# A change to a kernel

A Trainium2 kernel in raw Bass. Each change is traced through the code before it is run; then its result is given, and at the end why.

## The inputs

From the reference program:

~~~python
D_MODEL = 1024
BATCH = 1
SEQ = 256
DEPTH = 1
N_META = 16
BLOCK = 128
WINDOW = 128
ATTN_PAD = BLOCK - N_META
ATTN_WIDTH = D_MODEL // 2
HEAD_DIM = 64
N_Q_HEADS = ATTN_WIDTH // HEAD_DIM
N_KV_HEADS = 2
GQA = N_Q_HEADS // N_KV_HEADS
KV_WIDTH = N_KV_HEADS * HEAD_DIM
SSM_WIDTH = D_MODEL - ATTN_WIDTH
SSM_CH = 16
SSM_GROUPS = SSM_WIDTH // SSM_CH
SSM_STATE = 64
DT_MIN = 0.001
DT_MAX = 0.1
IN_WIDTH = ATTN_WIDTH + 2 * KV_WIDTH + SSM_WIDTH
PEER_HEADS = 8
PEER_N_KEYS = 128
PEER_EXPERTS = PEER_N_KEYS * PEER_N_KEYS
PEER_TOPK = 16
PEER_DK = 256
PEER_HALF = PEER_DK // 2
PEER_CHUNK = 256
NORM_EPS = 1e-6
MASK_VALUE = -1e30
DEPTH_2 = 2
A_HEADS = D_MODEL // (2 * HEAD_DIM)
B_HEADS = D_MODEL // (4 * HEAD_DIM)
C_HEADS = D_MODEL // (2 * HEAD_DIM)
D_HEADS = D_MODEL // (2 * HEAD_DIM)
D_KV_HEADS = D_HEADS // 4
A_W = A_HEADS * HEAD_DIM
B_W = B_HEADS * 2 * HEAD_DIM
C_W = C_HEADS * HEAD_DIM
D_W = D_HEADS * HEAD_DIM
D_KV_W = D_KV_HEADS * HEAD_DIM
MOBA_TOPK = 3
def setup_inputs(seed=0):
    out = dict(first_inputs(seed))
    for name, value in second_inputs(seed + 1).items():
        if name != "x":
            out[name + "_2"] = value
    return out
def setup_inputs(seed=0):
    import zlib
    import numpy as np
    out = dict(_drawn_inputs(seed))
    spreads = {}
    factors = {'q_norm_g': 3.518,
     'k_norm_g': 3.047,
     'attn_sinks': 38.056,
     'ssm_a_re': 8.0,
     'ssm_glu_b': 5.324,
     'attn_out_g': 3.241,
     'ssm_out_g': 3.164,
     'norm2_g': 3.062,
     'qkn_e_2': 6.618,
     'lam_e_2': 3.998,
     'subln_e_2': 4.211,
     'ln_o_2': 3.708,
     'qkn_o_2': 8.0,
     'phi_pe_2': 7.138}
    for name, (base, spread) in spreads.items():
        noise = np.random.default_rng([zlib.crc32(name.encode()), seed]).standard_normal(out[name].shape)
        drawn = base * np.exp(spread * noise) if base else spread * noise
        out[name] = jnp.asarray(drawn.astype(out[name].dtype))
    for name, factor in factors.items():
        out[name] = (out[name] * factor).astype(out[name].dtype)
    return out
~~~

## The kernel

This version passes the check below. Parts that the changes do not touch are left out, as marked.

~~~python
from contextlib import ExitStack
import numpy as np
import concourse.bass as bass
from concourse import mybir
ALU = mybir.AluOpType
ACT = mybir.ActivationFunctionType
AX = mybir.AxisListType
F32 = mybir.dt.float32
U32 = mybir.dt.uint32
P = 128
D = 1024
KT = D // P
# ... lines 13 to 29 left out
NKEY = 128
# ... lines 31 to 37 left out
for _name, _w in (("norm1", KT), ("mix", KT), ("ln_e", KT), ("ln_o", KT), ("norm2", KT), ("qn", 1), ("kn", 1),
# ... lines 39 to 61 left out
class Weights:
    def __init__(self, nc, core, ring, dram):
# ... lines 64 to 66 left out
        self.next = 0
        self.done_with = {}
    def free(self, i, sem, value):
        self.done_with[i] = (sem, value)
    def pump(self, sync):
        while self.next < len(LOADS) and (self.next < RING or self.next - RING in self.done_with):
            i = self.next
            m, c, n = LOADS[i]
            if i >= RING:
                sync.wait_ge(*self.done_with[i - RING])
            src = self.dram[m].rearrange("(k p) n -> p k n", p=P)
            sync.dma_start(self.ring[:, i % RING, 0:src.shape[1], 0:n],
                           src[:, :, c:c + n]).then_inc(self.loaded[i % RING], 16)
            self.next += 1
    def wait(self, pe, i):
        pe.wait_ge(self.loaded[i % RING], 16 * (i // RING + 1))
    def at(self, i, k, a, b):
        return self.ring[:, i % RING, k, a:b]
class Signal:
    def __init__(self, sem):
        self.sem, self.total = sem, 0
class Span:
    def __init__(self, signal):
        self.of, self.base = signal, signal.total
    def add(self, n=1):
        self.of.total += n
        return self.of.sem, n
    def at(self, n):
        return self.of.sem, self.base + n
class Chain:
    def __init__(self, eng, sem):
        self.eng, self.sem, self.n = eng, sem, 0
    def step(self, ins):
        self.mark(ins)
        self.wait()
    def mark(self, ins):
        self.n += 1
        ins.then_inc(*self.sem.add())
    def wait(self, behind=0):
        if self.n > behind:
            self.eng.wait_ge(*self.sem.at(self.n - behind))
def bc(ap, n):
    return ap.unsqueeze(2).to_broadcast([ap.shape[0], ap.shape[1], n])
def bm(ap, n):
    return ap.unsqueeze(1).to_broadcast([ap.shape[0], n, ap.shape[1]])
class Room:
    def __init__(self, nc, at, end):
        self.nc, self.start, self.at, self.end = nc, at, at, end
    def sb(self, name, shape, dt=F32):
        size = -(-int(np.prod(shape[1:])) * 4 // 32) * 32
        assert self.at + size <= self.end, (name, self.at + size - self.end)
        a = self.nc.alloc_sbuf_tensor_at(name, shape, dt, offset=self.at)
        self.at += size
        return a
class Tensors:
    def __init__(self, nc, core):
        self.nc, self.core, self.signals = nc, core, {}
        self.pe, self.dve, self.act, self.pool, self.sp = nc.tensor, nc.vector, nc.scalar, nc.gpsimd, nc.sync
    def sem(self, name):
        if name not in self.signals:
            self.signals[name] = Signal(self.core.enter_context(self.nc.semaphore(name)))
        return Span(self.signals[name])
    def col(self, name):
        return self.cols[:, slice(*COLS[name])]
    def row(self, name):
        return self.rows[:, slice(*ROWS[name])]
class Stage:
    def __init__(self, t, name):
        self.t, self.name = t, name
    def sb(self, name, shape, dt=F32):
        return self.t.room.sb(f"{self.name}_{name}", shape, dt)
    def sem(self, name):
        return self.t.sem(name)
    def __enter__(self):
        self.mark = self.t.room.at
        return self
    def __exit__(self, *a):
        self.t.room.at = self.mark
def steps(*programs):
    live = list(programs)
# ... lines 147 to 152 stand in the diff
        owed += per
        while owed >= 1.0:
            next(other, None)
            owed -= 1.0
        yield
def one_by_one(*stages):
    for stage in stages:
        yield from stage()
def paced(*stages):
    for stage, rate in stages:
        lane, owed, live = stage(), 0.0, True
        while live:
            owed += rate
            while owed >= 1.0 and live:
                owed -= 1.0
                live = next(lane, lane) is not lane
            yield
def run(lane):
    for _ in lane:
        pass
def norm1(t, T):
    turned, placed, rooted, normed = (t.sem(x) for x in ("n_turned", "n_placed", "n_rooted", "n_normed"))
    rows, c0 = (META, 0) if T == 2 else (P, META + T * P)
    x = t.xm[:, :] if T == 2 else t.X[:, T, :]
    xn = t.xmn[:, :] if T == 2 else t.HN[:, T, :]
    banks = ((t.PS[0], t.PS[1]), (t.PS[3], t.PS[4]), (t.PS[2],))[T]
    per = KT // len(banks)
    def act():
        t.act.wait_ge(t.constants, 32)
        t.act.wait_ge(t.tokens[T], 16)
        t.ach.step(t.act.activation(xn, x, ACT.Square, accum_out=t.ssq[0:rows, T:T + 1]))
        t.act.activation(t.root[0:rows, T:T + 1], t.ssq[0:rows, T:T + 1], ACT.Sqrt, bias=t.col("eps")[0:rows],
                         scale=1.0 / D).then_inc(*rooted.add())
        yield
        t.act.wait_ge(*normed.at(1))
        t.act.activation(xn, x, ACT.Copy, scale=t.rstd[0:rows, T:T + 1]).then_inc(*normed.add())
        yield
    def pe():
        yield
        t.pe.wait_ge(*normed.at(2))
        for h, bank in enumerate(banks):
            for k in range(per):
                ins = t.pe.transpose(bank[:, k * rows:(k + 1) * rows], xn[:, (per * h + k) * P:(per * h + k + 1) * P],
                                     t.ident[0:rows, 0:rows])
            ins.then_inc(*turned.add())
        yield
    def dve():
        t.dve.wait_ge(*rooted.at(1))
        t.dve.reciprocal(t.rstd[0:rows, T:T + 1], t.root[0:rows, T:T + 1]).then_inc(*normed.add())
        yield
        yield
        for h, bank in enumerate(banks):
            t.dve.wait_ge(*turned.at(h + 1))
            t.dve.tensor_tensor(t.XT[:, per * h:per * h + per, c0:c0 + rows],
                                bank[:, 0:per * rows].rearrange("p (k m) -> p k m", k=per),
                                bc(t.col("norm1")[:, per * h:per * h + per], rows), ALU.mult).then_inc(*placed.add())
        t.placed1[T] = placed.at(len(banks))
        yield
    return steps(act(), dve(), pe())
def project_u(t):
    summed, copied = t.sem("u_summed"), t.sem("u_copied")
    banks = (t.PS[5], t.PS[0], t.PS[1], t.PS[2])
    t.u_ready = copied
    def pe():
        for T in range(3):
            t.pe.wait_ge(*t.placed1[T])
        t.w.wait(t.pe, 0)
        for a in range(4):
            for k in range(KT):
                ins = t.pe.matmul(banks[a][:, 0:TOK], t.w.at(0, k, a * P, (a + 1) * P), t.XT[:, k, :], start=k == 0,
                                  stop=k == KT - 1)
                if k == KT // 2 - 1:
                    yield
            ins.then_inc(*summed.add())
            if a == 3:
                t.w.free(0, *summed.at(4))
            yield
    def act():
        for a in range(4):
            yield
            t.act.wait_ge(*summed.at(a + 1))
            t.act.activation(t.uT[:, a, :], banks[a][:, 0:TOK], ACT.Copy).then_inc(*copied.add())
            yield
    return steps(pe(), act())
def project_qkv(t, T):
    summed, copied = t.sem("qkv_summed"), t.sem("qkv_copied")
    c0 = META + T * P
    qb = t.PS[3] if T == 0 else t.PS[1]
    def pe():
        t.w.wait(t.pe, 1)
        t.pe.wait_ge(*t.u_ready.at(4))
        if T == 1:
            t.pe.wait_ge(*t.qkv_ready[0])
        for k in range(KT):
            ins = t.pe.matmul(t.PS[0][:, 0:256], t.XT[:, k, c0:c0 + P], t.w.at(1, k, 0, 256), start=k == 0,
                              stop=k == KT - 1)
            if k == KT // 2 - 1:
                yield
        ins.then_inc(*summed.add())
        if T == 0:
            yield
            for k in range(KT):
                ins = t.pe.matmul(t.PS[1][0:META, 0:256], t.XT[:, k, 0:META], t.w.at(1, k, 0, 256), start=k == 0,
                                  stop=k == KT - 1)
                if k == KT // 2 - 1:
# ... lines 258 to 281 left out
        for _ in range(4):
# ... lines 283 to 288 left out
    return steps(pe(), act())
def head_norm1(t, T):
    squared, rooted, normed, turned, placed = (
        t.sem(x) for x in ("h_squared", "h_rooted", "h_normed", "h_turned", "h_placed"))
    hd = lambda a: a.rearrange("p (h d) -> p h d", d=DH)
    n = 2 if T == 0 else 1
    def act():
# ... lines 296 to 301 left out
        t.act.wait_ge(*normed.at(1))
        t.act.activation(t.hrt[:, 0:10], t.hss[:, 0:10], ACT.Sqrt, bias=t.col("eps"),
                         scale=1.0 / DH).then_inc(*rooted.add())
        if T == 0:
            t.act.wait_ge(*normed.at(2))
            t.act.activation(t.hrt[0:META, 10:12], t.hss[0:META, 10:12], ACT.Sqrt, bias=t.col("eps")[0:META],
                             scale=1.0 / DH).then_inc(*rooted.add())
        yield
    def dve():
        yield
        t.dve.wait_ge(*squared.at(1))
        t.dve.tensor_reduce(t.hss[:, 0:10], hd(t.hsq[:, :]), AX.X, ALU.add).then_inc(*normed.add())
        if T == 0:
            t.dve.wait_ge(*squared.at(2))
            t.dve.tensor_reduce(t.hss[0:META, 10:12], hd(t.hsqm[:, :]), AX.X, ALU.add).then_inc(*normed.add())
        yield
        t.dve.wait_ge(*rooted.at(n))
# ... lines 319 to 322 left out
        t.dve.tensor_tensor(hd(t.qx[:, :]), hd(t.qn[:, T, :]), bc(t.hrs[:, 0:8], DH), ALU.mult).then_inc(*normed.add())
        for x in range(2):
            ins = t.dve.tensor_tensor(t.kx[:, :, x, :], hd(t.kv[:, T, 0:P]), bc(t.hrs[:, 8:10], DH), ALU.mult)
        ins.then_inc(*normed.add())
        if T == 0:
            for x in range(2):
                ins = t.dve.tensor_tensor(t.kxm[:, :, x, :], hd(t.kvm[:, 0:P]), bc(t.hrs[0:META, 10:12], DH), ALU.mult)
            ins.then_inc(*normed.add())
# ... lines 331 to 344 left out
    def pe():
# ... lines 346 to 349 left out
        t.pe.wait_ge(*normed.at(n + 1))
# ... lines 351 to 355 left out
        t.pe.wait_ge(*normed.at(n + 2))
        for g in range(2):
            ins = t.pe.transpose(t.PS[3][:, g * P:(g + 1) * P], t.kx[:, g].rearrange("p x d -> p (x d)"), t.ident[:, :])
        if T == 0:
            t.pe.wait_ge(*normed.at(n + 3))
# ... lines 361 to 365 left out
    return steps(act(), dve(), pe())
def attention1(t, T):
    scored, least, expd, sunk, turned, placed, mixed, written = (
        t.sem(x) for x in ("a_scored", "a_least", "a_expd", "a_sunk", "a_turned", "a_placed", "a_mixed", "a_written"))
# ... lines 370 to 465 left out
    return steps(pe(), dve(), act())
def mix_attention(t, T):
    rooted, turned, placed, summed, added = (
        t.sem(x) for x in ("m_rooted", "m_turned", "m_placed", "m_summed", "m_added"))
    f = load_of("w_out", T)
    banks = (t.PS[3], t.PS[2])
    def pe():
        t.pe.wait_ge(*t.attn_ready[T])
        t.pe.wait_ge(*t.heads_ready[1])
        for a in range(4):
            ins = t.pe.transpose(t.PS[2][:, a * P:(a + 1) * P], t.attn[T][:, a * P:(a + 1) * P], t.ident[:, :])
        ins.then_inc(*turned.add())
        yield
        yield
        for c in range(2):
            t.pe.wait_ge(*placed.at(1))
            t.w.wait(t.pe, f + c)
            for k in range(4):
                ins = t.pe.matmul(banks[c][:, :], t.mT[:, k, :], t.w.at(f + c, k, 0, 512), start=k == 0, stop=k == 3)
            ins.then_inc(*summed.add())
            yield
    def act():
        t.act.wait_ge(*t.attn_ready[T])
        t.ach.step(t.act.activation(t.zs[:, :, :].rearrange("p a m -> p (a m)"), t.attn[T][:, :], ACT.Square,
                                    accum_out=t.ssq[:, 3:4]))
        t.act.activation(t.root[:, 3:4], t.ssq[:, 3:4], ACT.Sqrt, bias=t.col("eps"),
                         scale=1.0 / 512).then_inc(*rooted.add())
        yield
    def dve():
        yield
        t.dve.wait_ge(*turned.at(1))
        t.dve.tensor_tensor(t.mT[:, :, :], t.PS[2][:, :].rearrange("p (a m) -> p a m", a=4),
                            bc(t.col("mix")[:, 0:4], P), ALU.mult).then_inc(*placed.add())
        t.dve.wait_ge(*rooted.at(1))
        t.dch.step(t.dve.reciprocal(t.rstd[:, 3:4], t.root[:, 3:4]))
        yield
        yield
        for c in range(2):
            t.dve.wait_ge(*summed.at(c + 1))
            t.dve.scalar_tensor_tensor(t.X[:, T, c * 512:(c + 1) * 512], banks[c][:, :], t.rstd[:, 3:4],
                                       t.X[:, T, c * 512:(c + 1) * 512], ALU.mult, ALU.add).then_inc(*added.add())
            yield
        t.half_added[T] = added.at(2)
    return steps(pe(), act(), dve())
def tables(t, W=SPAN + 1):
# ... lines 511 to 513 left out
    dts, turns, sines, folded = (t.sem(x) for x in ("t_dts", "t_turns", "t_sines", "t_folded"))
# ... lines 515 to 519 left out
        for _ in range(4):
# ... lines 521 to 580 left out
    return steps(act(), dve())
def ssm(t, T):
# ... lines 583 to 588 left out
    driven, rotated, scanned, back, read, kept, geld, gated, sigd, closed = (
        t.sem(x) for x in ("s_driven", "s_rotated", "s_scanned", "s_back", "s_read", "s_kept", "s_geld",
# ... lines 591 to 689 left out
        for _ in range(4):
# ... lines 691 to 734 left out
    return steps(pe(), dve(), pool(), act())
def close_mixer(t, T):
    squared, summed, rooted, added, turned, placed, normed = (
        t.sem(x) for x in ("c_squared", "c_summed", "c_rooted", "c_added", "c_turned", "c_placed", "c_normed"))
# ... lines 739 to 762 left out
    def act():
# ... lines 764 to 767 left out
        t.act.activation(t.root[:, 4:5], t.PS[6][:, 0:1], ACT.Sqrt, bias=t.col("eps"),
                         scale=1.0 / 512).then_inc(*rooted.add())
# ... lines 770 to 773 left out
        t.act.activation(t.root[:, 5:6], t.ssq[:, 5:6], ACT.Sqrt, bias=t.col("eps"),
                         scale=1.0 / D).then_inc(*rooted.add())
        yield
    def dve():
        yield
        t.dve.wait_ge(*t.half_added[T])
        t.dve.wait_ge(*rooted.at(1))
# ... lines 781 to 793 left out
        t.dve.wait_ge(*rooted.at(2))
        t.dve.wait_ge(*added.at(2))
        t.dve.reciprocal(t.rstd[:, 5 + T:6 + T], t.root[:, 5:6]).then_inc(*normed.add())
        t.dve.wait_ge(*normed.at(1))
        t.dve.scalar_tensor_tensor(t.HN[:, T, :], t.X[:, T, :], t.rstd[:, 5 + T:6 + T], t.row("norm2"), ALU.mult,
                                   ALU.mult).then_inc(*normed.add())
        t.rstd_ready[T], t.tokens_normed[T] = normed.at(1), normed.at(2)
        yield
    return steps(pe(), act(), dve())
def query(t, T):
    queried, qcopied, turned, placed, scored = (
        t.sem(x) for x in ("q_queried", "q_copied", "q_turned", "q_placed", "q_scored"))
# ... lines 806 to 809 left out
    def pe():
# ... lines 811 to 843 left out
        yield from project(0)
        yield from score(0)
        yield from project(1)
        for u in range(1, NQ):
            if u + 1 < NQ:
                yield from project(u + 1)
            yield from score(u)
    def act():
# ... lines 852 to 877 left out
        yield from wait_for(0)
# ... lines 879 to 883 left out
        yield from wait_for(1)
        for u in range(1, NQ):
            copy(u)
            if u + 1 < NQ:
                yield from wait_for(u + 1)
# ... lines 889 to 893 left out
    return steps(pe(), act())
class Peer:
    NI, RD, G = QT * PH, 3, 2
    def __init__(self, t, room, rows, slots):
# ... lines 898 to 908 left out
        self.expd, self.dotted, self.geld, self.acted, self.diagd, self.spent, self.total = (
            t.sem(x) for x in ("expd", "dotted", "geld", "acted", "diagd", "spent", "total"))
        self.chosen = t.chosen = t.sem("chosen")
        self.landed = [t.sem(f"rows_landed{i}") for i in range(slots)]
    def slot(self, n):
        return self.rows[:, n % self.slots, :]
    def top16(self, vals, inds, x, rest):
# ... lines 916 to 918 left out
        ch.step(dve.match_replace(rest, vals[:, 0:8], x, -3.0e38))
        ch.step(dve.max(vals[:, 8:16], rest))
        ch.step(dve.max_index(inds[:, 8:16], vals[:, 8:16], rest))
    def best_keys(self, it, side):
        t = self.t
        T, h = divmod(it, PH)
        t.dve.wait_ge(*t.head_scored[T].at(h + 1 if h < 2 else h // 2 + 2))
        rest = self.pairs[:, 1].rearrange("p a b -> p (a b)")[:, 0:NKEY]
        self.top16(self.v[:, side, :], self.iu[:, side, :], t.S[:, 2 * h + side, :], rest)
# ... lines 928 to 1047 left out
    def begin(self):
        for it in range(2):
            for part in range(4):
                self.choose(it, part)
            if it == 0:
                self.weigh(0)
            yield
def norm_transpose(nc, core, name, t, src, gain, groups, weights, meta=None, first=None):
# ... lines 1056 to 1061 left out
    with Stage(t, name) as s:
# ... lines 1063 to 1067 left out
        summed, mean, root, normed, turned, placed, vchain, achain = (
            s.sem(x) for x in ("summed", "mean", "root", "normed", "turned", "placed", "vchain", "achain"))
        with nc.Block(no_gpsimd_drain=True) as block:
# ... lines 1071 to 1088 left out
            def _(dve):
# ... lines 1090 to 1102 left out
                for n, (a, rows, _, i) in enumerate(parts):
                    if groups:
# ... lines 1105 to 1110 left out
                        for g in range(G):
                            ins = dve.tensor_scalar(xn[0:rows, i, g * w:(g + 1) * w], a[:, g * w:(g + 1) * w],
                                                    rstd[0:rows, i * G + g:i * G + g + 1], None, ALU.mult)
                            ins.then_inc(*normed.add())
# ... lines 1115 to 1118 left out
            def _(pe):
                for n, (a, rows, _, i) in enumerate(parts):
                    if groups:
                        pe.wait_ge(*normed.at(G * (n + 1)))
# ... lines 1123 to 1132 left out
class HeadNorms:
    def __init__(self, s, groups):
        self.groups = groups
        self.offs = [0]
        for a, _ in groups:
# ... lines 1138 to 1140 left out
        self.squared, self.mean, self.root = s.sem("h_squared"), s.sem("h_mean"), s.sem("h_root")
        self.steps = s.sem("h_steps")
# ... lines 1143 to 1155 left out
    def vector(self, dve, first, end):
        if self.chain is None:
            self.chain = Chain(dve, self.steps)
# ... lines 1159 to 1171 left out
def project(nc, core, name, t, jobs, weights, loads=(), ahead=None, norms=(), spans=None):
    with Stage(t, name) as s:
        summed, out_v, out_a, landed = (s.sem(x) for x in ("summed", "out_v", "out_a", "landed"))
# ... lines 1175 to 1237 left out
def head_norm(nc, core, name, t, parts, weights, ready=()):
    with Stage(t, name) as s:
# ... lines 1240 to 1246 left out
        squared, mean, root, normed, turned, placed, vchain = (
            s.sem(x) for x in ("squared", "mean", "root", "normed", "turned", "placed", "vchain"))
# ... lines 1249 to 1254 left out
        with nc.Block(no_gpsimd_drain=True) as block:
# ... lines 1256 to 1273 left out
            def _(dve):
# ... lines 1275 to 1285 left out
                def scale(n):
# ... lines 1287 to 1298 left out
                    dve.sem_inc(*normed.add())
# ... lines 1300 to 1315 left out
            def _(pe):
                nd = 0
                for i, (n, heads, _, _, _) in enumerate(turns):
                    rows = parts[n][0].shape[0]
                    pe.wait_ge(*normed.at(n + 1))
# ... lines 1321 to 1328 left out
def attention(nc, core, name, t, units, outs, weights, bias, sinks=None, twice=None):
    NU = len(units)
    R = 3
    with Stage(t, name) as s:
# ... lines 1333 to 1341 left out
        scored, least, expd, sunk, counted, turned, placed, mixed, written, vch = (
            s.sem(x) for x in ("scored", "least", "expd", "sunk", "counted", "turned", "placed", "mixed",
# ... lines 1344 to 1468 left out
def even_gates(nc, core, t, pj, o3, weights):
    with Stage(t, "egate") as s:
# ... lines 1471 to 1475 left out
        sgz, lams, lexp, vch, squared, mean, root = (
            s.sem(x) for x in ("sgz", "lams", "lexp", "vch", "squared", "mean", "root"))
# ... lines 1478 to 1516 left out
def odd_gates(nc, core, t, pj, branches, weights):
    with Stage(t, "ogate") as s:
# ... lines 1519 to 1521 left out
        opened, vch = s.sem("opened"), s.sem("vch")
# ... lines 1523 to 1547 left out
def compress(nc, core, t, pj, ck, weights):
    NC = 15
    with Stage(t, "cmp") as s:
# ... lines 1551 to 1557 left out
        loaded, doubled, turned, placed, hidden, pcopied, active, done, vch = (
            s.sem(x) for x in ("loaded", "doubled", "turned", "placed", "hidden", "pcopied", "active", "done",
# ... lines 1560 to 1606 left out
                        rhs = KC[:, 2 * x:2 * x + 2, 2 * j:2 * j + 16 * (NC - 1) + 1:16]
                        ins = pe.matmul(t.PS[5][:, x * 2 * NC:(x + 1) * 2 * NC].rearrange("p (h n) -> p h n", h=2),
                                        w1[:, x, j, :], rhs, start=j == 0, stop=j == 15)
                ins.then_inc(*hidden.add())
                pe.wait_ge(*active.at(2))
                for x in range(2):
                    for h in range(2):
                        ins = pe.matmul(t.PS[6][0:NC, (2 * x + h) * DH:(2 * x + h + 1) * DH],
                                        hid[:, x, h * NC:(h + 1) * NC], w2[:, x, :], start=True, stop=True)
                ins.then_inc(*done.add())
            @block.scalar
            def _(act):
                act.wait_ge(*hidden.at(2))
                act.wait_ge(*pcopied.at(1))
                for x in range(2):
                    act.activation(hid[:, x, :], t.PS[5][:, x * 2 * NC:(x + 1) * 2 * NC], ACT.Silu,
                                   bias=pcol[:, x:x + 1]).then_inc(*active.add())
def first_block(t, dram):
    t.constants, t.late, t.ssm_in, t.keys_in = (
        t.core.enter_context(t.nc.semaphore(x)) for x in ("constants_in", "late_in", "ssm_in", "keys_in"))
    t.tokens = [t.core.enter_context(t.nc.semaphore(f"tokens_in{i}")) for i in range(3)]
    t.dch, t.ach, t.pch = (Chain(e, t.sem(x)) for e, x in ((t.dve, "dve_chain"), (t.act, "act_chain"),
                                                           (t.pool, "pool_chain")))
    t.placed1, t.qkv_ready, t.heads_ready, t.attn_ready, t.half_added = ({} for _ in range(5))
    t.mixed_ready, t.x_turned, t.rstd_ready, t.tokens_normed, t.scores_ready = ({} for _ in range(5))
    t.head_scored = [t.sem(f"head_scored{T}") for T in range(QT)]
    area = t.area
    t.COS, t.SIN = (area.sb(x, [P, ST, SPAN + 1]) for x in ("cos", "sin"))
    t.br, t.bi = (area.sb(x, [P, 4, P]) for x in ("br", "bi"))
    t.cpr, t.cnr, t.cni = (area.sb(x, [P, ST, 2 * SC]) for x in ("cpr", "cnr", "cni"))
    t.diagd = area.sb("diagd", [P, 4, P])
    start = area.at
    t.a4, t.b4 = (area.sb(x, [P, 2, SPAN]) for x in ("a4", "b4"))
    t.v2, t.r2 = area.sb("v2", [P, 2, SPAN]), area.sb("r2", [P, 2, 2, SPAN])
    over = Room(t.nc, start, area.at)
    t.qs, t.qT = over.sb("qs", [P, 512]), over.sb("qT", [P, 4, P])
    start = area.at
    t.g4 = area.sb("g4", [P, 2, 4, P])
    t.xt = Room(t.nc, start, area.at).sb("xt", [P, KT, P])
    t.uT = area.sb("uT", [P, 4, TOK])
    t.zT, t.sg, t.mT, t.zs = (area.sb(x, [P, 4, P]) for x in ("zT", "sg", "mT", "zs"))
    t.small = area.sb("small", [P, 12, ST])
    t.last, t.state, t.st4 = area.sb("last", [P, 2, ST]), area.sb("state", [P, 2, ST]), area.sb("st4", [P, 4, ST])
    t.ssq, t.root, t.rstd = (area.sb(x, [P, 8]) for x in ("ssq", "root", "rstd"))
    t.S = area.sb("S", [P, 2 * PH, NKEY])
    t.HN = area.sb("HN", [P, QT, D])
    start = area.at
    t.keys = area.sb("keys", [P, 2 * PH, NKEY])
    over = Room(t.nc, start, area.at)
    t.cr, t.ci, t.ct = (over.sb(x, [P, ST, 2 * SC]) for x in ("cr", "ci", "ct"))
    attn1 = area.sb("attn1", [P, 512])
    slots = (area.end - area.at - 12000) // (2 * D * 4)
    start = area.at
    rows = area.sb("expert_rows", [P, slots, 2 * D])
    over = Room(t.nc, start, area.at)
    peer = Peer(t, area, rows, slots)
    print("slots", slots, area.end - area.at, over.end-over.at)
    t.window = over.sb("window", [P, 2 * P + META])
    t.xm = over.sb("xm", [META, D])
    t.xmn = Room(t.nc, over.at, over.end).sb("xmn", [META, D])
    t.qn, t.kv, t.kvm = over.sb("qn", [P, QT, 512]), over.sb("kv", [P, QT, 256]), over.sb("kvm", [META, 256])
    t.XT = over.sb("x_t1", [P, KT, TOK])
    t.qx, t.kx, t.kxm = over.sb("qx", [P, 512]), over.sb("kx", [P, 2, 2, DH]), over.sb("kxm", [META, 2, 2, DH])
    t.hsq, t.hsqm = over.sb("hsq", [P, 640]), over.sb("hsqm", [META, P])
    t.hss, t.hrt, t.hrs = (over.sb(x, [P, 12]) for x in ("hss", "hrt", "hrs"))
    t.QTt, t.KTt = over.sb("QTt", [P, QT, 4, P]), over.sb("KTt", [P, 2, SEQ + META])
    t.as_, t.ap = (over.sb(x, [P, 3, SEQ + META]) for x in ("as", "ap"))
    t.apt = over.sb("apt", [P, 2, 3, P])
    t.nsink, t.amn, t.adsk, t.aden, t.arden = (over.sb(x, [P, PH]) for x in ("nsink", "amn", "adsk", "aden", "arden"))
    t.attn = [over.sb("attn0", [P, 512]), attn1]
    print("over", over.end-over.at)
    for a, n in ((t.ident[:, :], "ident"), (t.cols[:, :], "cols")):
        t.act.dma_start(a, dram[n]).then_inc(t.constants, 16)
    for a, n in ((t.rows[:, :], "rows"), (t.window[:, :], "window")):
        t.act.dma_start(a, dram[n]).then_inc(t.late, 16)
    for a, n in ((t.br, "b_re"), (t.bi, "b_im"), (t.cr, "c_re"), (t.ci, "c_im")):
        t.act.dma_start(a[:, :, :], dram[n]).then_inc(t.ssm_in, 16)
    t.sp.dma_start(t.X[:, 0, :], dram["x"][0:P, :]).then_inc(t.tokens[0], 16)
    t.sp.dma_start(t.xm[:, :], dram["meta_tokens"]).then_inc(t.tokens[2], 16)
    t.sp.dma_start(t.X[:, 1, :], dram["x"][P:SEQ, :]).then_inc(t.tokens[1], 16)
# ... lines 1687 to 1701 stand in the diff
    run(mixer)
# ... lines 1703 to 1718 stand in the diff
            for a, m in ((t.bias[:, :, :], "alibi"), (t.count[:, :], "count"), (t.cbias[:, :, :, :], "cbias")):
                t.sp.dma_start(a, dram[m]).then_inc(bias_in, 16)
        t.w.pump(t.sp)
    for engine in (t.pe, t.dve, t.act, t.pool, t.sp):
        engine.wait_ge(*peer.total.at(2 * QT))
    t.dve.wait_ge(bias_in, 48)
def second_block(nc, core, t, dram, out, w):
    def pairs_of(src, c, gain, scaled, dst):
        return [(src[:, q, c:c + 512].rearrange("p (h d) -> p h d", d=DH),
                 [(2 * a, gain, scaled, dst[:, a, q * P:(q + 1) * P]) for a in range(4)]) for q in range(QT)]
    def heads_of(src, starts):
        return [(src[:, q, c:c + (P if c > 2560 else 512)].rearrange("p (h d) -> p h d", d=DH),
                 QT * (c // CHUNK) + q) for c in starts for q in range(QT)]
    def causal(Qt, Kt, Vs, vcol, width, of_out, cols_of, kv=None, vw=DH):
        units = []
        for q in range(QT):
            for h in range(8):
                b = DH * (h % 2)
                g = h // 2 if kv is None else kv(h)
                ks = [(Kt[b:b + DH, g, n * P:(n + 1) * P], Vs[:, n, vcol(h):vcol(h) + vw])
                      for n in range(q + 1)]
                units.append((Qt[b:b + DH, h // 2, q * P:(q + 1) * P], ks, None, of_out(q, h), cols_of(h)))
        return units
    hcols = lambda h: (h * DH, (h + 1) * DH)
    alibi = lambda i, s=lambda h: h: t.bias[:, s(i % 8), P:] if i < 8 else t.bias[:, s(i % 8), :]
    norm_transpose(nc, core, "n4", t, t.X, "ln_e", 1, w)
    with Stage(t, "ev") as s1:
        pj = s1.sb("proj", [P, QT, 4096])
        project(nc, core, "p5", t, natural_jobs(t, w, "w_in_e", pj), w,
                norms=heads_of(pj, (0, 512, 2048, 2560)), spans={5: (0, 4), 13: (4, 8)})
        g4 = t.col("qkn_e")
        with Stage(t, "ev1") as s2:
            T = [s2.sb(f"T{i}", [P, 4, SEQ]) for i in range(2)]
            head_norm(nc, core, "hn2", t, pairs_of(pj, 0, g4[:, 0:1], True, T[0])
                      + pairs_of(pj, 512, g4[:, 1:2], False, T[1]), w, ready=range(4))
            attention(nc, core, "a2", t,
                      causal(T[0], T[1], pj, lambda h: 1024 + h * DH, 512, lambda q, h: q, hcols),
                      [(t.mixed[:, q, 0:512].rearrange("p (h d) -> p h d", d=DH), None) for q in range(QT)],
                      w, alibi, twice=lambda i: t.count[:, P:] if i < 8 else t.count[:, :])
        with Stage(t, "ev2") as s2:
            o3 = s2.sb("o3", [P, QT, 8, 2 * DH])
            T = [s2.sb(f"T{i}", [P, 4, SEQ]) for i in range(2)]
            head_norm(nc, core, "hn3", t, pairs_of(pj, 2048, g4[:, 2:3], True, T[0])
                      + pairs_of(pj, 2560, g4[:, 3:4], False, T[1]), w, ready=range(4))
            attention(nc, core, "a3", t,
                      causal(T[0], T[1], pj, lambda h: 3072 + (h // 2) * P, 512, lambda q, h: 2 * q + h // 4,
                             lambda h: ((h % 4) * P, (h % 4 + 1) * P), vw=P),
                      [(o3[:, q, 4 * c:4 * c + 4, :], None) for q in range(QT) for c in range(2)],
                      w, lambda i: alibi(i, lambda h: 2 * (h // 2) + 1))
            even_gates(nc, core, t, pj, o3, w)
    norm_transpose(nc, core, "n5", t, t.mixed, None, 0, w)
    project(nc, core, "p6", t, natural_jobs(t, w, "w_out_e", t.X, "add"), w)
    norm_transpose(nc, core, "n6", t, t.X, "ln_o", 1, w)
    with Stage(t, "od") as s1:
        pj = s1.sb("proj", [P, QT, 3864])
        O = [s1.sb(f"O{i}", [P, QT, 8, DH]) for i in range(3)]
        project(nc, core, "p7", t, natural_jobs(t, w, "w_in_o", pj), w,
                norms=heads_of(pj, (0, 512, 2048, 2816, 3072)), spans={5: (0, 4), 13: (4, 10)})
        g6 = t.col("qkn_o")
        with Stage(t, "od1") as s2:
            T = [s2.sb(f"T{i}", [P, 4, SEQ]) for i in range(2)]
            head_norm(nc, core, "hn4", t, pairs_of(pj, 0, g6[:, 0:1], True, T[0])
                      + pairs_of(pj, 512, g6[:, 1:2], False, T[1]), w, ready=range(4))
            attention(nc, core, "a4", t,
                      causal(T[0], T[1], pj, lambda h: 1024 + h * DH, 512, lambda q, h: q, hcols),
                      [(t.mixed[:, q, 0:512].rearrange("p (h d) -> p h d", d=DH), None) for q in range(QT)],
                      w, alibi)
        with Stage(t, "od2") as s2:
            QD = s2.sb("QD", [P, 4, SEQ])
            KS, KW = s2.sb("KS", [P, 2, SEQ]), s2.sb("KW", [P, 2, SEQ])
            KC = s2.sb("KC", [P, 2, 15])
            ck = s2.sb("ck", [15, 2, 2, DH])
            compress(nc, core, t, pj, ck, w)
            parts = pairs_of(pj, 2048, g6[:, 2:3], True, QD)
            for q in range(QT):
                tok = slice(q * P, (q + 1) * P)
                for c, gi, dst in ((2816, 4, KS), (3072, 5, KW)):
                    parts.append((pj[:, q, c:c + P].rearrange("p (h d) -> p h d", d=DH),
                                  [((g,), g6[:, gi:gi + 1], False, dst[:, g, tok]) for g in range(2)]))
            parts.append((ck[:, 0], [((g,), g6[:, 3:4], False, KC[:, g, :]) for g in range(2)]))
# ... lines 1799 to 1850 left out
def layout(i):
# ... lines 1852 to 1857 left out
    col("norm1", tiles(i["norm1_g"][0]))
# ... lines 1859 to 1901 left out
def kernel(**inputs):
    import concourse.bacc as bacc
    from concourse.bass_utils import run_bass_kernel_spmd
    arrays = {k: np.ascontiguousarray(a) for k, a in layout({k: np.asarray(a) for k, a in inputs.items()}).items()}
# ... lines 1906 to 1912 left out
~~~

## The check

Each version is built for the chip and then run in the instruction-level simulator with its race detector on. The run must end, and the outputs must be finite and agree with the reference within bounds. A version can fail by a data race, a semaphore race, a deadlock, NaN or inf, wrong values, a read of memory that it has not written, or a refusal by the build. The simulator fills memory that was never written with NaN and refuses most reads of bytes that still belong to an earlier tile.

## Change 1, to the kernel above

~~~diff
--- before.py
+++ after.py
@@ -147,6 +147,8 @@
     while live:
         live = [p for p in live if next(p, live) is not live]
         yield
+def side_by_side(*lanes):
+    yield from steps(*lanes)
 def beside(main, other, per):
     owed = 0.0
     for _ in main:
@@ -1687,15 +1689,17 @@
     t.w.pump(t.sp)
     table = tables(t)
     next(table)
-    run(beside(one_by_one(lambda: norm1(t, 0), lambda: norm1(t, 2)), table, 0.5))
-    run(beside(norm1(t, 1), table, 0.5))
+    run(beside(side_by_side(norm1(t, 0), norm1(t, 1), norm1(t, 2)), table, 0.5))
+    next(table)
+    next(table)
     inputs = project_u(t)
     for _ in range(3):
         next(inputs)
-    mixer = one_by_one(lambda: inputs, lambda: project_qkv(t, 0), lambda: project_qkv(t, 1),
+    mixer = one_by_one(lambda: side_by_side(table, inputs), lambda: project_qkv(t, 0), lambda: project_qkv(t, 1),
                        lambda: head_norm1(t, 0), lambda: attention1(t, 0), lambda: head_norm1(t, 1),
                        lambda: mix_attention(t, 0), lambda: attention1(t, 1))
-    run(beside(table, mixer, 1))
+    for _ in range(3):
+        next(mixer)
     t.sp.wait_ge(*t.folded)
     t.sp.dma_start(t.keys[:, :, :], dram["keys"]).then_inc(t.keys_in, 16)
     run(beside(ssm(t, 0), mixer, 1.2))
@@ -1703,16 +1707,20 @@
     t.w.pump(t.sp)
     run(close_mixer(t, 0))
     t.w.pump(t.sp)
-    run(query(t, 0))
-    run(peer.begin())
+    asked, started = query(t, 0), peer.begin()
+    for _ in range(7):
+        next(asked)
+    next(started)
+    for _ in range(7):
+        next(asked)
+    next(started)
     t.w.pump(t.sp)
     peer.gathers()
-    rest = paced((lambda: mix_attention(t, 1), 1.0), (lambda: ssm(t, 1), 1.0), (lambda: close_mixer(t, 1), 1.0),
-                 (lambda: query(t, 1), 0.7))
+    rest = paced((lambda: asked, 2.0), (lambda: mix_attention(t, 1), 1.0), (lambda: ssm(t, 1), 1.0),
+                 (lambda: close_mixer(t, 1), 1.0), (lambda: query(t, 1), 0.7))
     bias_in = t.core.enter_context(t.nc.semaphore("bias_in"))
     for n, _ in enumerate(steps(peer.vector(), peer.scalar(), peer.tensor())):
-        if n >= 6:
-            next(rest, None)
+        next(rest, None)
         if n == 140:
             assert 1 in t.scores_ready
             t.sp.wait_ge(*t.mixed_ready[1])
~~~

### Trace

1. The diff, in order.
 - Hunk 1 adds `side_by_side(*lanes)`, which yields from `steps(*lanes)`.
 - Hunk 2a replaces norm1(0), then norm1(2), then norm1(1) by `side_by_side(norm1(t, 0), norm1(t, 1), norm1(t, 2))`. It touches `n_turned`, `n_placed`, `n_rooted`, `n_normed`, `ssq`, `root`, `rstd`, `HN`, `xmn`, `XT` and PS[0] to PS[4]. Two `next(table)` follow.
 - Hunk 2b puts `table` beside `inputs` inside `mixer` and advances the mixer three steps before the SP wait on `t.folded`.
 - Hunk 3 interleaves `query(t, 0)` with `peer.begin()`, seven and seven steps, puts the remainder of `asked` into `rest`, and starts `rest` at n = 0 instead of n = 6.

2. When are the three norm1 stages built? `norm1` is a plain function that returns `steps(act(), dve(), pe())`. Its first line, `turned, placed, rooted, normed = (t.sem(x) ...)`, runs at the call. `t.sem` returns a fresh `Span`, with `self.base = signal.total`. The total grows only in `add`, which is reached when the inner generators are advanced. The arguments of `side_by_side` are evaluated before any lane advances, so all three stages get the totals that stand before norm1(0) issues anything. No other printed user of the `n_` names exists, so every base is 0. Before the change, the lambdas of `one_by_one` delayed norm1(2) until norm1(0) had been issued, and norm1(1) was called after that `run`. The bases there were distinct.

3. First round of emission. `steps` advances each live lane once, in order.
 - Lane T=0: ACT waits on `tokens[0]`, does Square with its chain wait, then Sqrt into `root[:, 0:1]`; `n_rooted` goes to 1. DVE emits `wait_ge(n_rooted, 1)`, then the reciprocal of `root[:, 0:1]`; `n_normed` total 1. PE yields.
 - Lane T=1: ACT waits on `tokens[1]`, does Square, then Sqrt into `root[:, 1:2]`; total of `n_rooted` 2. DVE emits `t.dve.wait_ge(*rooted.at(1))`, which is base 0 + 1 = 1, then the reciprocal of `root[:, 1:2]`; `n_normed` total 2.
 - Lane T=2: ACT does Sqrt into `root[0:16, 2:3]`; `n_rooted` total 3. DVE again waits for 1 and reads `root[0:16, 2:3]`; `n_normed` total 3.

4. Does anything else order the DVE read of `root[:, 1:2]` behind the ACT Sqrt that writes it? The DVE queue holds: wait for rooted 1, reciprocal 0, wait for rooted 1, reciprocal 1. The first Sqrt satisfies both waits. ACT's chain semaphore is waited on by ACT alone. The table lane is not advanced in this round, since `beside` adds 0.5 after the first trip and needs 1.0. The step emitted by the earlier `next(table)` precedes both Sqrts, so it cannot carry a later edge. The Trainium architecture overview says that engines run in parallel and synchronise only through semaphores. The read at DVE and the write at ACT are therefore unordered.

5. How would timing fall? After Sqrt 0, ACT still has to wait for `tokens[1]` and run a 1024-element Square, which costs about 0.85 µs for the elements alone by the ScalarE page's 0.833 ns per element. DVE needs one `[128, 1]` reciprocal before it reaches the second one. Reciprocal 1 most likely reads `root` bytes never written, hence NaN, and ACT writes them later. The missing edge exists on every schedule.

6. Second round. ACT for T=0 waits `normed.at(1)` = 1 and copies with `rstd[:, 0:1]`; that wait happens to be right. ACT for T=1 also waits for 1, although reciprocal 1 is the second DVE increment, so `rstd[:, 1:2]` is read with no edge to its write. PE for T=0 waits for `n_normed` at 2. That value can come from DVE's reciprocals 0 and 1 with no Copy done, so the transposes can read `HN[:, 0, :]` while ACT writes it. Value 2 can also come from reciprocal 0 plus Copy 0. ACT and DVE increment the same semaphore unordered, so PE's wait for 2 can be met in either way, which is a semaphore race as well. In the old order the reciprocal gave 1, the Copy gave 2, and the wait named both.

7. PSUM side. DVE for T=1 waits `turned.at(1)` = 1 and `turned.at(2)` = 2, which T=0's transposes into PS[0] and PS[1] satisfy. It then reads PS[3] and PS[4] while PE may be writing them. Likewise T=2 waits for 1 and reads PS[2]. `t.placed1[T] = placed.at(len(banks))` yields 2, 2 and 1 where the full total is 5, so `project_u` may read `XT` before all of it is placed. The bank tuples are disjoint, so the allocation of banks is not itself the fault.

8. Could these waits hang? All thresholds are lower than or equal to the totals issued, and each lane's needed increments exist. Weaker waits pass early; no deadlock comes from this hunk.

9. Table and mixer. The table generator was made before, so its own spans are unaffected, and `project_u` is called after the norm totals are final. `lambda: side_by_side(table, inputs)` reuses live generators, and the later projections stay lazy. Whether `t.folded` is set after these few steps depends on lines of `tables` that are left out.

10. Query and Peer. `best_keys` waits on `t.head_scored[T].at(...)`, a threshold fixed in advance. Whether seven query steps suffice rests on left-out lines. The later stages in `paced` are still lambdas, so their spans are formed one after another. Nothing printed here outranks the norm1 fault, which comes near the start of the program.

11. Weighing. The certain fault is the eager construction of three norm1 stages with equal bases. The earliest consequence is the DVE reciprocal of `root[:, 1:2]`, unordered against the ACT Sqrt. The race detector should report this as a data race. The mixed ACT and DVE increments of `n_normed` (semaphore race) and the NaN read from unwritten `root` are the competing labels. The forecast is a data race.

Verdict before the run: it fails with a data race (chance of passing: 3 in 100).

### Result

The version read memory that it had not written, or went out of bounds.

~~~text
RuntimeError: Attempt to read data for sbuf tensor root_85 (id: 42) accessed memory that's uninitialized
~~~

## Trying a fix

Steps 2 to 5 found this fault: the message's uninitialized `root_85` is the `root` tensor read by the early reciprocal, through equal bases on `n_rooted`. Steps 6 and 7 need separate counts too, so each `T` must have its own four semaphores; later bases alone would leave increments racing.

~~~diff
--- before.py
+++ after.py
@@ -174,5 +174,6 @@
         pass
 def norm1(t, T):
-    turned, placed, rooted, normed = (t.sem(x) for x in ("n_turned", "n_placed", "n_rooted", "n_normed"))
+    turned, placed, rooted, normed = (
+        t.sem(f"{x}{T}") for x in ("n_turned", "n_placed", "n_rooted", "n_normed"))
     rows, c0 = (META, 0) if T == 2 else (P, META + T * P)
     x = t.xm[:, :] if T == 2 else t.X[:, T, :]
~~~

Each lane now counts only its own Sqrt, reciprocal, Copy, transposes and placements, so every threshold names the intended producer and the three lanes stay interleaved. Eight more semaphores are used, which probably fit. The larger risk is a second fault in the moved table or query steps, hidden until now: an ACT queue order that deadlocks, or a buffer reused by `ssm` without an edge. A pass is somewhat more likely than not. Chance of passing: 62 in 100.

The patched version passed the check.

The run bears out the shared counters as the cause: the patch alone turned the refusal into a pass. It cures the fault and keeps the whole change, at the cost of eight more semaphores. The second fault feared in the forecast did not show, but the table and query hunks rest on lines left out, so the pass is the only evidence for them. The words that each `T` "must have its own four semaphores" are too strong. Only for `n_normed` would bases that count stage by stage not do, since ACT and DVE both raise it and reciprocals 1 and 2 are not ordered behind Copy 0. Each of the other three is raised by one engine in the order of `T`, so distinct bases would do for them. The patched version was not run on a chip.

## Why change 1 failed

The deciding rule is in the code: a `Span` takes its base at the call, so stages built together get equal bases. On a shared counter whose increments are all equal, a right base is enough only where every increment that a wait does not count is ordered after the wait or after the increments that it counts. Issuing the stages in turn gave both: each later stage's base took in all earlier increments, and its waits and the queue order put its own increments after them. A chip would be harmed: the architecture page orders engines only by semaphores, so DVE could take a stale `root` and produce a wrong `rstd`.

The trace in hindsight. Step 11 chose the wrong outcome, although steps 2 to 5 had the cause. It said "The race detector should report this as a data race" and assumed, untested, that a missing edge is reported as a race before anything else. Step 5 had already put the read ahead of the first write ("`root` bytes never written"). The check as stated refuses a read of memory not written, and `t.root` has no printed writer of column 1 before the Sqrt of T=1. With the reader first in time, the refusal stops the run at the read.

The faults named in steps 6 and 7 also follow from the code. No run shows them apart from the first one, and the patched version has none of them, because each stage counts on its own signals.

To carry over. When stages that took turns are built together, check when each one's semaphore base is fixed and whether they share a counter. If a too-early wait lets a reader such as this DVE reciprocal run before the first write of its SBUF bytes, forecast the uninitialised read rather than the race.
